# A change to a kernel

A Trainium2 kernel in Tile. Each change is traced through the code before it is run; then its result is given, and at the end why.

## The inputs

From the reference program:

~~~python
D_MODEL = 1024
BATCH = 1
SEQ = 256
DEPTH = 2
F32 = jnp.float32
CTX_LEN = 256
GRID_W = 64
HEAD_DIM = 64
GROUP_WIDTH = D_MODEL // 4
BLOCK = 128
NORM_EPS = 1e-6
ROPE_BASE = 10000.0
SWA_HEADS = GROUP_WIDTH // HEAD_DIM
SWA_KV_HEADS = SWA_HEADS // 2
WINDOW = 128
RET_HEADS = GROUP_WIDTH // HEAD_DIM
RET_CHUNK = 128
DIFF_HEADS = GROUP_WIDTH // HEAD_DIM
DIFF_DIM = HEAD_DIM // 2
LRU_WIDTH = GROUP_WIDTH
LRU_BLOCKS = 4
LRU_BLOCK = LRU_WIDTH // LRU_BLOCKS
CONV_WIDTH = 4
LRU_C = 8.0
D_FF = 2816
N_EXPERTS = 8
TOP_K = 2
D_FF_EXPERT = 3584
PROJ_WIDTHS = (
    SWA_HEADS * HEAD_DIM, SWA_KV_HEADS * HEAD_DIM, SWA_KV_HEADS * HEAD_DIM,
    RET_HEADS * HEAD_DIM, RET_HEADS * HEAD_DIM, RET_HEADS * HEAD_DIM, RET_HEADS * HEAD_DIM,
    DIFF_HEADS * 2 * DIFF_DIM, DIFF_HEADS * 2 * DIFF_DIM, DIFF_HEADS * HEAD_DIM,
    LRU_WIDTH, LRU_WIDTH)
D_IN = sum(PROJ_WIDTHS)
kernel_name = 'hybrid_parallel_heads_dit_block'
~~~

The reference program's inputs, by name, type and shape:

~~~text
x: float32 [1, 256, 1024]
c: float32 [1, 1024]
ctx: float32 [1, 256, 1024]
c_ctx: float32 [1024]
w_ada: float32 [2, 1024, 6144]
b_ada: float32 [2, 6144]
g_norm1: float32 [2, 1024]
g_norm2: float32 [2, 1024]
w_in: float32 [2, 1024, 2816]
w_out: float32 [2, 1024, 1024]
attn_sink: float32 [2, 4]
ret_decay_logit: float32 [2, 2, 4]
ret_gn: float32 [2, 256]
diff_lambda: float32 [2, 4, 32]
diff_gn: float32 [2, 256]
conv_w: float32 [2, 4, 256]
conv_b: float32 [2, 256]
lru_wa: float32 [2, 2, 4, 64, 64]
lru_ba: float32 [2, 2, 256]
lru_wx: float32 [2, 2, 4, 64, 64]
lru_bx: float32 [2, 2, 256]
lru_lambda: float32 [2, 2, 256]
ffn_w1: float32 [1, 1024, 2816]
ffn_w3: float32 [1, 1024, 2816]
ffn_w2: float32 [1, 2816, 1024]
moe_router: float32 [1, 1024, 8]
moe_w1: float32 [1, 8, 1024, 3584]
moe_w3: float32 [1, 8, 1024, 3584]
moe_w2: float32 [1, 8, 3584, 1024]
final_norm: float32 [1024]
~~~

## The kernel

This version passes the check below. Parts that the changes do not touch are left out, as marked.

~~~python
import math
from contextlib import ExitStack
import numpy as np
import concourse.bass as bass
import concourse.tile as tile
from concourse import mybir
F32 = mybir.dt.float32
F32R = mybir.dt.float32r
I32 = mybir.dt.int32
U32 = mybir.dt.uint32
AF = mybir.ActivationFunctionType
ALU = mybir.AluOpType
AX = mybir.AxisListType
PSUM = bass.MemoryType.PSUM
P = 128
D = 1024
KT = D // P
NL = 256
NT = 512
HD = 64
WINDOW = 128
EPS = 1e-6
FF = 2816
NF = FF // P
HF = NF // 2
NE = 8
FE = 3584
NCH = FE // 512
CAPS = ((128,), (128, 64), (128,), (128,), (128,), (64,), (64,), (64,))
BIG = {5: ((0, 2), (1, 5)), 6: ((2, 1), (3, 3), (4, 5)), 7: ((5, 1), (6, 4))}
OVER = tuple(sum(c) for c in CAPS)
NEG = -1e30
GELU_C = math.sqrt(2.0 / math.pi)
_LC = {}
# ... lines 35 to 43 left out
NCST = _off
_TA = {n: i * P for i, n in enumerate(("ident", "ones", "half", "r64", "r32"))}
NTA = P * len(_TA)
_TR = {n: i * P for i, n in enumerate(("iota", "iota64", "fold"))}
NTR = P * len(_TR)
NTS = P + 24
_TM = {"ma": 0, "mb": P, "cosA": 256, "sinA": 512, "cosR": 768, "sinR": 1024, "cosD": 1280, "sinD": 1536}
NTM = 1792
class Net:
    def __init__(self, ctx, tc, I, out):
        self.ctx, self.tc, self.nc, self.I, self.out = ctx, tc, tc.nc, I, out
        nc = self.nc
        self.uid = 0
        self.const = ctx.enter_context(tc.tile_pool(name="const", bufs=1))
        self.cst = self.const.tile([P, NCST], F32, name="cst")
        self.tab = self.const.tile([P, NTA], F32, name="tab")
        self.X = self.const.tile([P, KT, NT], F32, name="X")
        self.mod = [self.const.tile([P, 48, 2], F32, name=f"mod{l}") for l in range(2)]
        self.amp = [[self.const.tile([P, KT, 2], F32, name=f"amp{l}{i}") for i in range(2)] for l in range(2)]
        self.sc = self.const.tile([P, KT, 32], F32, name="sc")
# ... lines 64 to 68 left out
    def load_x(self):
        for h in range(2):
            self.nc.sync.dma_start(self.X[:, 4 * h:4 * h + 4], self.I["xT"][:, 4 * h:4 * h + 4])
    def nm(self, s):
        self.uid += 1
        return f"{s}_{self.uid}"
    def c(self, name, l=0, i=None, n=1):
        o, w = _LC[l, name]
        return self.cst[:, o:o + w] if i is None else self.cst[:, o + i:o + i + n]
    def t(self, name, n=P):
        if name in _TR:
            return self.tabr[:, _TR[name]:_TR[name] + n]
        return self.tab[:, _TA[name]:_TA[name] + n]
    def stile(self, tag, dt, base, i):
        n = self.nr[i]
        self.nr[i] += 1
        more = self.extra[1 + i] if self.extra else 0
        own = n % (base + more) >= base
        pool, bufs, t = (self.extra[0], more, tag + "x") if own else (self.stream, base, tag)
        return pool, dict(tag=t, bufs=bufs)
    def raw(self, src, n=2048):
        pool, kw = self.stile("raw", F32, 3, 0)
        t = pool.tile([P, 2048], F32, name=self.nm("raw"), **kw)
        self.nc.sync.dma_start(t[:, :n], src)
        return t
    def split(self, t, n=2048, step=1024):
        out = []
        for c in range(0, n, step):
            m = min(step, n - c)
            pool, kw = self.stile("w", F32R, 3, 1)
            hi = pool.tile([P, 1024], F32R, name=self.nm("whi"), **{**kw, "tag": kw["tag"] + "hi"})
            lo = pool.tile([P, 1024], F32R, name=self.nm("wlo"), **{**kw, "tag": kw["tag"] + "lo"})
            self.nc.scalar.activation(hi[:, :m], t[:, c:c + m], AF.Copy)
            self.nc.vector.tensor_sub(lo[:, :m], t[:, c:c + m], hi[:, :m].bitcast(F32))
            out.append((hi, lo))
        return out
    def weights(self, src, n=2048, step=1024):
        return self.split(self.raw(src, n), n, step)
    def to_parts(self, hi, lo, src):
        self.nc.scalar.activation(hi, src, AF.Copy)
        self.nc.vector.tensor_sub(lo, src, hi.bitcast(F32))
    def mm3(self, out, lhi, llo, rhi, rlo, first, last):
        mm = self.nc.tensor.matmul
        mm(out, llo, rhi, start=first, stop=False)
        mm(out, lhi, rlo, start=False, stop=False)
        mm(out, lhi, rhi, start=False, stop=last)
    def silu_c(self):
        nc = self.nc
        nc.vector.memset(self.sc, 0.0)
        cc = self.c("c")
        th = self.const.tile([P, 16], F32, name="thc")
        nc.scalar.activation(th, cc, AF.Tanh, scale=0.5)
        nc.vector.scalar_tensor_tensor(th, th, 1.0, cc, ALU.add, ALU.mult)
        nc.vector.tensor_scalar(self.sc[:, :, 0:2], th.rearrange("p (k s) -> p k s", s=2), 0.5, None, ALU.mult)
    def scratch(self, pool, bufs):
        return lambda name: pool.tile([P, 512], F32, tag="t", name=self.nm(name), bufs=bufs)
    def ada(self, l, g, scratch):
        nc = self.nc
        st = {}
        def step(k):
            if k == 0:
                st["ps"] = self.ps.tile([P, 512], F32, tag="ada", name=self.nm("ada"), bufs=1)
            w = self.raw(self.I["ada"][l, g, k])
            for j in range(4):
                nc.tensor.matmul(st["ps"][32 * j:32 * j + 32, :], self.sc[:, k, :], w[:, j * 512:(j + 1) * 512],
                                 start=k == 0, stop=k == KT - 1)
        def last():
            sb = scratch()("adas")
            nc.scalar.activation(sb, st["ps"], AF.Copy)
            pt = self.ps.tile([P, 512], F32, tag="tp", name=self.nm("adat"))
            for j in range(4):
                nc.tensor.transpose(pt[:, j * P:(j + 1) * P], sb[:, j * P:(j + 1) * P], self.t("ident"))
# ... lines 141 to 152 left out
    def tick(self, n=1):
        for _ in range(n):
            if self.bg:
                self.bg.pop(0)()
    def mcol(self, l, i, k, s):
        return self.mod[l][:, i * 8 + k, s:s + 1]
    def rstd(self, n, pool):
        nc = self.nc
        acc = pool("nacc")
        for k in range(KT):
            if k == 0:
                nc.scalar.activation(acc[:, :n], self.X[:, k, :n], AF.Square)
                continue
            sq = pool("nsq")
            nc.scalar.activation(sq[:, :n], self.X[:, k, :n], AF.Square)
            nc.vector.tensor_add(acc[:, :n], acc[:, :n], sq[:, :n])
        return self.inv_rms(acc, n, 1.0 / D, 1, pool)
    def inv_rms(self, sq, n, scale, halves, pool):
        nc = self.nc
# ... lines 172 to 174 left out
        pc = self.ps.tile([P, 512], F32, tag="tp", name=self.nm("nms"))
        for t in range(nt):
            nc.tensor.matmul(pc[:, t * halves:(t + 1) * halves], sq[:, t * P:(t + 1) * P], cols, start=True, stop=True)
        r = self.const.tile([P, 8], F32, tag="rs", name=self.nm("rs"), bufs=2)
        nc.scalar.activation(r[:, :nt * halves], pc[:, :nt * halves], AF.Sqrt, bias=self.c("eps"), scale=scale)
        nc.vector.reciprocal(r[:, :nt * halves], r[:, :nt * halves])
        pr = self.ps.tile([P, 512], F32, tag="tp", name=self.nm("nrb"))
        dg = pool("dg")
        for h in range(halves):
            for t in range(nt):
                i = t * halves + h
                if i % 4 == 0 and i:
                    dg = pool("dg")
                d = dg[:, (i % 4) * P:(i % 4 + 1) * P]
                nc.vector.tensor_scalar(d, self.t("ident"), r[:, i:i + 1], None, ALU.mult)
                nc.tensor.matmul(pr[h * w:(h + 1) * w, t * P:(t + 1) * P], self.t("ones", w), d, start=True, stop=True)
        return pr
    def norm_mod(self, l, i, n, pool, hhi, hlo, y):
        nc = self.nc
        r = self.rstd(n, pool)
        for k in range(KT):
            nc.vector.tensor_mul(y[:, k, :n], self.X[:, k, :n], r[:, :n])
            for s in range(n // NL):
                v = y[:, k, s * NL:(s + 1) * NL]
                a, b = self.amp[l][i][:, k, s:s + 1], self.mcol(l, 3 * i, k, s)
                if hhi is not None:
                    nc.scalar.activation(hhi[:, k, s * NL:(s + 1) * NL], v, AF.Identity, scale=a, bias=b)
                nc.vector.tensor_scalar(v, v, a, b, ALU.mult, ALU.add)
            if hhi is not None:
                nc.vector.tensor_sub(hlo[:, k, :n], y[:, k, :n], hhi[:, k, :n].bitcast(F32))
    def mixers(self, l):
        nc, tc, I = self.nc, self.tc, self.I
        full = l == 0
        nq = NT if full else NL
        with ExitStack() as cx:
            mp = cx.enter_context(tc.tile_pool(name=f"mix{l}", bufs=1))
            hhi = self.hp.tile([P, KT, NT], F32R, tag="hhi", name=f"hhi{l}")
            hlo = self.hp.tile([P, KT, NT], F32R, tag="hlo", name=f"hlo{l}")
            self.tm = mp.tile([P, NTM], F32, name=f"tm{l}")
            bd = mp.tile([P, 8, P], F32, name=f"bd{l}")
            self.mp = mp
            o = mp.tile([P, KT, NT], F32, name=f"o{l}")
# ... lines 217 to 223 left out
            cols = self.small(l)
            if not full:
                self.bg = self.route_start(l)
            def proj(w, i, n):
                hi, lo = w[i]
                ps = self.ps.tile([P, 512], F32, tag="mm", name=self.nm("pp"))
                for k in range(KT):
                    s = slice(k * P, (k + 1) * P)
                    self.mm3(ps[:, :n], hi[:, s], lo[:, s], hhi[:, k, :n], hlo[:, k, :n], k == 0, k == KT - 1)
                return ps
            def pair(j, n):
                w = self.weights(I["win"][l, j])
                self.tick()
                return [proj(w, i, n) for i in range(2)]
            V = mp.tile([P, 4, 640], F32, name=f"V{l}")
            mm = nc.tensor.matmul
            for ch in range(2):
                pv = [self.ps.tile([P, 512], F32, tag=t, name=self.nm("pv")) for t in ("mm", "mm", "sc", "sc")]
                for kh in range(2):
                    for q, (hi, lo) in enumerate(self.weights(I["winv"][l, ch, kh], 1280, 640)):
                        for tt in range(4):
                            ts = slice(tt * P, (tt + 1) * P)
                            for kk in range(2):
                                k = 4 * kh + 2 * q + kk
                                ws = slice(kk * 320, (kk + 1) * 320)
                                mm(pv[tt][:, :320], hhi[:, k, ts], lo[:, ws], start=k == 0, stop=False)
                                mm(pv[tt][:, :320], hhi[:, k, ts], hi[:, ws], start=False, stop=False)
                                mm(pv[tt][:, :320], hlo[:, k, ts], hi[:, ws], start=False, stop=k == KT - 1)
                for tt in range(4):
                    nc.scalar.activation(V[:, tt, ch * 320:(ch + 1) * 320], pv[tt][:, :320], AF.Copy)
            lx = [self.lru_in(l, j, ps) for j, ps in enumerate(pair(0, NT))]
            ly = [self.gelu_in(ps, nq) for ps in pair(1, nq)]
            for j in range(2):
                self.lru(l, j, lx[j], ly[j], bd, cols, o[:, 6 + j, :], full)
            dq = [self.rope(ps, nq, 32 ** -0.5, "D", "r32") for ps in pair(2, nq)]
            dk = [self.rope(ps, NT, 1.0, "D", "r32") for ps in pair(3, NT)]
            self.diff(l, dq, dk, V, cols, o, full)
            rq = [self.rope(ps, nq, 1.0, "R", "r64") for ps in pair(4, nq)]
            rk = [self.rope(ps, NT, HD ** -0.5, "R", "r64") for ps in pair(5, NT)]
            rg = [self.silu_in(ps, nq) for ps in pair(6, nq)]
            self.retention(l, rq, rk, rg, V, cols, o, full)
            aq = [self.rope(ps, nq, HD ** -0.5, "A", "r64") for ps in pair(7, nq)]
            w = self.weights(I["wink"][l], 1024)
            ak = self.rope(proj(w, 0, NT), NT, 1.0, "A", "r64")
            self.swa(l, aq, ak, V, cols, o, full)
            if l == 0:
                self.tick(18)
            ohi = self.hp.tile([P, KT, NT], F32R, tag="hhi", name=f"ohi{l}")
            olo = self.hp.tile([P, KT, NT], F32R, tag="hlo", name=f"olo{l}")
            for k in range(KT):
                self.to_parts(ohi[:, k, :nq], olo[:, k, :nq], o[:, k, :nq])
            for j in range(4):
                w = self.weights(I["wout"][l, j])
                for i in range(2):
                    m = 2 * j + i
                    hi, lo = w[i]
                    ps = self.ps.tile([P, 512], F32, tag="mm", name=self.nm("po"))
                    for k in range(KT):
                        s = slice(k * P, (k + 1) * P)
                        self.mm3(ps[:, :nq], hi[:, s], lo[:, s], ohi[:, k, :nq], olo[:, k, :nq], k == 0, k == KT - 1)
                    self.residual(l, 2, m, ps, nq)
                    if not full:
                        self.route_step(l, m)
            if not full:
                self.route(l)
    def residual(self, l, i, m, ps, n):
        for s in range(n // NL):
            sl = slice(s * NL, (s + 1) * NL)
            self.nc.vector.scalar_tensor_tensor(self.X[:, m, sl], ps[:, sl], self.mcol(l, i, m, s),
                                                self.X[:, m, sl], ALU.mult, ALU.add)
    SLOTS = dict(qk=10, a=8, p=5, pt=3, n=3, hn=2)
    def T(self, name, tag="a"):
        return self.mp.tile([P, 520], F32, tag=tag, name=self.nm(name), bufs=self.SLOTS[tag])[:, :512]
    def S(self, name, n=1, bufs=4):
        return self.mp.tile([P, n], F32, tag=f"s{n}", name=self.nm(name), bufs=bufs)
    def softplus_neg(self, out, z, n):
        nc = self.nc
        w = self.mp.tile([P, 5, n], F32, tag="spn", name=self.nm("spn"), bufs=2)
# ... lines 302 to 305 left out
        nc.scalar.activation(e, e, AF.Exp)
        nc.vector.tensor_scalar(s, e, 2.0, None, ALU.add)
        nc.vector.reciprocal(s, s)
        nc.vector.tensor_mul(s, s, e)
        nc.vector.tensor_mul(s2, s, s)
        nc.vector.tensor_scalar(q, s2, 2.0 / 17, 2.0 / 15, ALU.mult, ALU.add)
        for d in (13, 11, 9, 7, 5, 3, 1):
            nc.vector.tensor_mul(q, q, s2)
            nc.vector.tensor_scalar(q, q, 2.0 / d, None, ALU.add)
        nc.vector.tensor_mul(q, q, s)
        nc.vector.tensor_add(out, q, a)
    def small(self, l):
        nc, mp = self.nc, self.mp
        r = {}
        sp2 = mp.tile([P, 2, 4], F32, name=f"sp2{l}")
# ... lines 321 to 324 left out
        hb = mp.tile([P, 8], F32, name=f"hb{l}")
# ... lines 326 to 328 left out
        lg = mp.tile([P, 4, 8], F32, name=f"lg{l}")
# ... lines 330 to 334 left out
        lam = mp.tile([P, 4], F32, name=f"lam{l}")
        dl2 = mp.tile([P, 2, 32], F32, name=f"dl2{l}")
# ... lines 337 to 341 left out
        self.lam_init = 0.8 - 0.6 * math.exp(-0.3 * l)
        nc.vector.tensor_scalar(lam[:, 2:3], lam[:, 2:3], self.lam_init, None, ALU.add)
        r["lam"] = lam[:, 2:3]
        gn = mp.tile([P, 4], F32, name=f"gn{l}")
# ... lines 346 to 349 left out
    def decay(self, h, lg, dist):
        nc = self.nc
        dpos, dneg, dl = dist
        W = []
        a = self.T("wa")[:, :384]
        nc.vector.tensor_scalar(a, dpos, lg[:, 0, h:h + 1], None, ALU.mult)
        nc.vector.scalar_tensor_tensor(a, dneg, lg[:, 0, 4 + h:5 + h], a, ALU.mult, ALU.add)
        nc.scalar.activation(a, a, AF.Exp)
        nc.vector.scalar_tensor_tensor(a, dl, 0.0, a, ALU.is_equal, ALU.add)
        W.append(a)
        a = self.T("wa")[:, :384]
# ... lines 361 to 366 left out
    def tmv(self, name):
        return self.tm[:, _TM[name]:_TM[name] + NL]
    def rope(self, ps, n, scale, kind, rot):
        nc = self.nc
        q = self.T("rp", "qk")
        nc.scalar.activation(q[:, :n], ps[:, :n], AF.Copy, scale=scale)
        pr = self.ps.tile([P, 512], F32, tag="tp", name=self.nm("rot"))
        nc.tensor.matmul(pr[:, :NL], self.t(rot), q[:, :NL], start=True, stop=True)
        m = self.T("rm", "n")
        nc.vector.tensor_mul(m[:, :NL], pr[:, :NL], self.tmv("sin" + kind))
        nc.vector.tensor_mul(q[:, :NL], q[:, :NL], self.tmv("cos" + kind))
        nc.vector.tensor_add(q[:, :NL], q[:, :NL], m[:, :NL])
        return q
    def silu_in(self, ps, n):
        nc = self.nc
        g = self.T("sg", "qk")
        nc.scalar.activation(g[:, :n], ps[:, :n], AF.Tanh, scale=0.5)
        nc.vector.scalar_tensor_tensor(g[:, :n], g[:, :n], 1.0, ps[:, :n], ALU.add, ALU.mult)
        return g
    def gelu_in(self, ps, n):
        nc = self.nc
        y, z = self.T("gy"), self.T("gz", "n")
        nc.scalar.activation(y[:, :n], ps[:, :n], AF.Copy)
        nc.scalar.activation(z[:, :n], ps[:, :n], AF.Square)
        nc.vector.tensor_scalar(z[:, :n], z[:, :n], 0.044715, 1.0, ALU.mult, ALU.add)
        nc.vector.tensor_mul(z[:, :n], z[:, :n], y[:, :n])
        nc.scalar.activation(z[:, :n], z[:, :n], AF.Tanh, scale=GELU_C)
        nc.vector.scalar_tensor_tensor(y[:, :n], z[:, :n], 1.0, y[:, :n], ALU.add, ALU.mult)
        return y
    def lru_in(self, l, j, ps):
        nc = self.nc
        xp = self.mp.tile([P, 520], F32, tag="a", name=self.nm("xp"), bufs=self.SLOTS["a"])
# ... lines 399 to 404 left out
        w = self.c("convw", l)
        nc.vector.tensor_scalar(uv, xp[:, :, 0:256], w[:, 4 * j:4 * j + 1], self.c("convb", l, j), ALU.mult, ALU.add)
        for t in range(1, 4):
            nc.vector.scalar_tensor_tensor(uv, xp[:, :, t:t + 256], w[:, 4 * j + t:4 * j + t + 1], uv, ALU.mult, ALU.add)
        return u
    def lru(self, l, j, u, gl, bd, cols, o, full):
# ... lines 411 to 413 left out
        for d in range(2):
            th = []
            for g in range(2):
                ps = self.ps.tile([P, 512], F32, tag="mm", name=self.nm("gate"))
# ... lines 418 to 445 left out
    def head_rstd(self, y, n):
        nc = self.nc
        sq = self.T("hq", "hn")
        nc.scalar.activation(sq[:, :n], y[:, :n], AF.Square)
        return self.inv_rms(sq, n, 1.0 / HD, 2, lambda name: self.T(name, "n"))
    def transpose_p(self, p, nk):
        nc = self.nc
        pt = self.ps.tile([P, 512], F32, tag="tp", name=self.nm("ptp"))
        for i in range(nk):
            nc.tensor.transpose(pt[:, i * P:(i + 1) * P], p[:, i * P:(i + 1) * P], self.t("ident"))
        t = self.T("pt", "pt")
        nc.scalar.activation(t[:, :nk * P], pt[:, :nk * P], AF.Copy)
        return t
    def blocks(self, full):
        return [(0, 0, 4), (P, 0, 4)] + ([(2 * P, NL, 2), (3 * P, NL, 2)] if full else [])
    def pv(self, po, h, q0, k0, nk, pt, V, vcol):
        r = (h % 2) * HD
        for i in range(nk):
            self.nc.tensor.matmul(po[r:r + HD, q0:q0 + P], V[:, k0 // P + i, vcol:vcol + HD],
                                  pt[:, i * P:(i + 1) * P], start=i == 0, stop=i == nk - 1)
    def diff(self, l, q, k, V, cols, o, full):
        nc = self.nc
        n = NT if full else NL
        for j in range(2):
            po = self.ps.tile([P, 512], F32, tag="acc", name=self.nm("do"), bufs=1)
            for h in (2 * j, 2 * j + 1):
                for q0, k0, nk in self.blocks(full):
# ... lines 473 to 475 left out
                    for m in range(2):
                        r = (h % 2) * HD + 32 * m
                        ps = self.ps.tile([P, 512], F32, tag="sc", name=self.nm("ds"))
# ... lines 479 to 498 left out
    def swa(self, l, q, k, V, cols, o, full):
# ... lines 500 to 502 left out
        for j in range(2):
            po = self.ps.tile([P, 512], F32, tag="acc", name=self.nm("ao"), bufs=1)
            for h in (2 * j, 2 * j + 1):
                g = h // 2
                r = g * HD
                for bi, (q0, k0, nk) in enumerate(self.blocks(full)):
                    w = nk * P
                    ps = self.ps.tile([P, 512], F32, tag="sc", name=self.nm("as"))
# ... lines 511 to 528 left out
    def retention(self, l, q, k, g, V, cols, o, full):
# ... lines 530 to 536 left out
        for j in range(2):
            po = self.ps.tile([P, 512], F32, tag="acc", name=self.nm("ro"), bufs=1)
            for h in (2 * j, 2 * j + 1):
                r = (h % 2) * HD
                W = self.decay(h, cols["lg"], dist)
                for qs, keys in [(0, ((0, 0), (1, 0), (2, 1), (3, 1)))] + ([(NL, ((2, 0), (3, 0)))] if full else []):
                    for i, (kt, tb) in enumerate(keys):
                        if i % 2 == 0:
                            ps = self.ps.tile([P, 512], F32, tag="sc", name=self.nm("rs"))
# ... lines 546 to 551 left out
                        nc.tensor.matmul(po[r:r + HD, qs:qs + NL], V[:, kt, P + HD * h:P + HD * h + HD],
                                         sw[:, c:c + NL], start=i == 0, stop=i == len(keys) - 1)
            y = self.T("ry", "hn")
            nc.scalar.activation(y[:, :n], po[:, :n], AF.Copy)
            rs = self.head_rstd(y, n)
            nc.vector.tensor_mul(y[:, :n], y[:, :n], rs[:, :n])
            nc.vector.scalar_tensor_tensor(o[:, 2 + j, :n], y[:, :n], cols["gn"][:, j:j + 1], g[j][:, :n],
                                           ALU.mult, ALU.mult)
    def ffn(self, l):
        nc, I = self.nc, self.I
        with self.tc.tile_pool(name="ffn", bufs=1) as fp:
            hhi = self.hp.tile([P, KT, NT], F32R, tag="hhi", name="fhhi")
            hlo = self.hp.tile([P, KT, NT], F32R, tag="hlo", name="fhlo")
            self.extra = (fp, 2, 2)
            y = fp.tile([P, HF, NT], F32, tag="uhi", name="fy")
# ... lines 567 to 569 left out
            for hf in range(2):
                uhi = fp.tile([P, HF, NT], F32R, tag="uhi", name=f"uhi{hf}")
                ulo = fp.tile([P, HF, NT], F32R, tag="ulo", name=f"ulo{hf}")
                f = 0
                while f < HF:
                    nf = 2 if f == 0 else 1
                    w = [self.weights(I["ffn13"][hf * HF + f + i]) for i in range(nf)]
                    pss = [[self.ps.tile([P, 512], F32, tag=t, name=self.nm("pf")) for t in ("mm", "sc")] for _ in range(nf)]
                    todo = [(i, q, k) for i in range(nf) for q in range(2) for k in range(KT)]
                    if nf > 1 and hf == 0:
                        todo.sort(key=lambda x: x[2])
                    for i, q, k in todo:
# ... lines 582 to 584 left out
                    for i in range(nf):
                        u = fp.tile([P, NT], F32, tag="u", name=self.nm("u"), bufs=2)
# ... lines 587 to 591 left out
                for m in range(KT):
                    w = self.weights(I["ffn2"][hf, m], HF * P)
                    ps = self.ps.tile([P, 512], F32, tag=("mm", "sc")[m % 2], name=self.nm("pf2"))
# ... lines 595 to 600 left out
    def route_start(self, l):
        nc, rp = self.nc, self.rp
        st = self.rt = {}
        mk = st["mk"] = lambda name, shape, dt=F32: rp.tile(shape, dt, name=name)
        st["tab"] = mk("tabs", [P, NTS])
        st["rw"] = mk("rw", [P, KT, NE])
        nc.sync.dma_start(st["tab"], self.I["tabs"])
        nc.sync.dma_start(st["rw"], self.I["router"])
        bias = mk("rbias", [P, NE])
        def step(half):
            sh = self.T("sh", "n")
# ... lines 612 to 614 left out
            pt = self.ps.tile([P, 512], F32, tag="ada", name=self.nm("sht"), bufs=1)
            for i in range(4):
                nc.tensor.transpose(pt[:, i * P:(i + 1) * P], sh[:, i * P:(i + 1) * P], self.t("ident"))
            for tt in range(2):
                nc.scalar.activation(self.X[:, 4 * half:4 * half + 4, NL + tt * P:NL + (tt + 1) * P],
                                     pt.rearrange("p (k c) -> p k c", k=4), AF.Copy)
            pb = self.ps.tile([P, 512], F32, tag="ada", name=self.nm("shr"), bufs=1)
            for i in range(4):
# ... lines 623 to 629 left out
    def route_step(self, l, m):
        nc, st = self.nc, self.rt
        x = self.X[:, m, :NL]
        if m == 0:
            st["lg"] = [self.ps.tile([P, 512], F32, tag="tp", name=self.nm("lgt")) for _ in range(2)]
            st["zt"] = [self.ps.tile([P, 512], F32, tag=t, name=self.nm("zt"), bufs=n)
                        for t, n in (("sc", 2), ("sc", 2), ("acc", 1), ("ada", 1))]
            st["acc"] = self.T("racc", "hn")
        z = self.T("z")[:, :NL]
        nc.scalar.activation(z, x, AF.Copy, scale=self.amp[l][1][:, m, 0:1])
        sq = st["acc"] if m == 0 else self.T("rsq", "n")
        nc.scalar.activation(sq[:, :NL], x, AF.Square)
        if m == 0:
            nc.scalar.activation(self.S("rd"), sq[:, :1], AF.Sqrt)
        else:
            nc.vector.tensor_add(st["acc"][:, :NL], st["acc"][:, :NL], sq[:, :NL])
        for tt in range(2):
            zz = z[:, tt * P:(tt + 1) * P]
            nc.tensor.matmul(st["lg"][tt][:, :NE], zz, st["rw"][:, m], start=m == 0, stop=m == KT - 1)
            nc.tensor.transpose(st["zt"][2 * tt + m // 4][:, m % 4 * P:(m % 4 + 1) * P], zz, self.t("ident"))
    def route(self, l):
        nc, st = self.nc, self.rt
        mk = st["mk"]
        tab = st["tab"]
        upper, io8, low, over = tab[:, :P], tab[:, P:P + 8], tab[:, P + 8:P + 16], tab[:, P + 16:P + 24]
        ps = self.ps.tile([P, 512], F32, tag="mm", name=self.nm("rss"))
        for tt in range(2):
            nc.tensor.matmul(ps[:, tt:tt + 1], st["acc"][:, tt * P:(tt + 1) * P], self.t("ones", 1), start=True, stop=True)
        rs = mk("rrs", [P, 2])
        nc.scalar.activation(rs, ps[:, :2], AF.Sqrt, bias=self.c("eps"), scale=1.0 / D)
        nc.vector.reciprocal(rs, rs)
        M = mk("M", [P, 2, NE])
        gate = mk("gate", [P, 2, NE])
        T2 = range(2)
        lg, mx, fx, w, oh = ([mk(f"{n}{tt}", sh) for tt in T2] for n, sh in (
            ("lgt", [P, NE]), ("mx", [P, 8]), ("fx", [P, 8]), ("w", [P, 4]), ("oh", [P, 2, NE])))
        ix = [mk(f"ix{tt}", [P, 8], U32) for tt in T2]
        for tt in T2:
            nc.vector.scalar_tensor_tensor(lg[tt], st["lg"][tt][:, :NE], rs[:, tt:tt + 1], st["bias"], ALU.mult, ALU.add)
            nc.vector.max(mx[tt], lg[tt])
            nc.vector.max_index(ix[tt], mx[tt], lg[tt])
            nc.vector.tensor_copy(fx[tt], ix[tt])
            for i in range(2):
                nc.vector.tensor_scalar(oh[tt][:, i], io8, fx[tt][:, i:i + 1], None, ALU.is_equal)
            nc.vector.tensor_add(M[:, tt], oh[tt][:, 0], oh[tt][:, 1])
        ps = self.ps.tile([P, 512], F32, tag="mm", name="cnt")
        nc.tensor.matmul(ps[:, 0:8], upper, M[:, 0], start=True, stop=True)
        nc.tensor.matmul(ps[:, 8:16], upper, M[:, 1], start=True, stop=False)
        nc.tensor.matmul(ps[:, 8:16], self.t("ones"), M[:, 0], start=False, stop=True)
        nc.tensor.matmul(ps[:, 16:24], self.t("ones"), M[:, 0], start=True, stop=False)
        nc.tensor.matmul(ps[:, 16:24], self.t("ones"), M[:, 1], start=False, stop=True)
        pos = mk("pos", [P, 3, NE])
        nc.scalar.activation(pos.rearrange("p a e -> p (a e)"), ps[:, 0:24], AF.Copy)
        pm = mk("pm", [P, 2, NE])
        nc.vector.tensor_scalar(pm, M, -4096.0, 4096.0, ALU.mult, ALU.add)
        nc.vector.tensor_add(pm, pm, pos[:, :2])
        for tt in T2:
            for half in range(2):
                xs = self.X[:, 4 * half:4 * half + 4, NL + tt * P:NL + (tt + 1) * P]
                zt = st["zt"][2 * tt + half].rearrange("p (k c) -> p k c", k=4)
                nc.vector.scalar_tensor_tensor(xs, zt, rs[:, tt:tt + 1], xs, ALU.mult, ALU.add)
        for tt in T2:
            nc.vector.tensor_sub(w[tt][:, 0:1], mx[tt][:, 1:2], mx[tt][:, 0:1])
            nc.scalar.activation(w[tt][:, 1:2], w[tt][:, 0:1], AF.Exp)
            nc.vector.tensor_scalar(w[tt][:, 2:3], w[tt][:, 1:2], 1.0, None, ALU.add)
            nc.vector.reciprocal(w[tt][:, 2:3], w[tt][:, 2:3])
            nc.vector.tensor_mul(w[tt][:, 3:4], w[tt][:, 1:2], w[tt][:, 2:3])
            nc.vector.tensor_scalar(oh[tt][:, 0], oh[tt][:, 0], w[tt][:, 2:3], None, ALU.mult)
            nc.vector.scalar_tensor_tensor(gate[:, tt], oh[tt][:, 1], w[tt][:, 3:4], oh[tt][:, 0], ALU.mult, ALU.add)
        key, cmp, rank = mk("key", [P, NE]), mk("cmp", [P, NE, NE]), mk("rank", [P, NE])
        nc.vector.tensor_scalar(key, low, 1e-3, None, ALU.mult)
        nc.vector.tensor_add(key, key, pos[:, 2])
        kf = key.unsqueeze(1).to_broadcast([P, NE, NE])
        ke = key.unsqueeze(2).to_broadcast([P, NE, NE])
        nc.vector.tensor_tensor(cmp, kf, ke, ALU.is_gt)
        nc.vector.reduce_sum(rank, cmp, AX.X)
        perm = mk("perm", [P, NE, NE])
        nc.vector.tensor_tensor(perm, rank.unsqueeze(1).to_broadcast([P, NE, NE]),
                                io8.unsqueeze(2).to_broadcast([P, NE, NE]), ALU.is_equal)
        def by_slot(name, v):
            tmp = mk(name + "_t", [P, NE, NE])
            nc.vector.tensor_mul(tmp, perm, v.unsqueeze(1).to_broadcast([P, NE, NE]))
            r = mk(name, [P, NE])
            nc.vector.reduce_sum(r, tmp, AX.X)
            return r
        order = by_slot("order", io8)
        count = by_slot("count", pos[:, 2])
        self.oi, self.ci = mk("oi", [P, NE], I32), mk("ci", [P, NE + 1], I32)
        nc.vector.tensor_copy(self.oi, order)
        more = mk("more", [P, NE + 1])
        nc.vector.tensor_sub(more[:, :NE], count, over)
        nc.vector.tensor_scalar(more[:, :NE], more[:, :NE], 0.0, None, ALU.max)
        nc.vector.reduce_sum(more[:, NE:], more[:, :NE], AX.X)
        nc.vector.tensor_copy(self.ci, more)
        sp, sg = ([by_slot(f"{n}{tt}", v[:, tt]) for tt in T2] for n, v in (("sp", pm), ("sg", gate)))
        self.spos = [[pm[:, tt, 0:1] if q == 0 else sp[tt][:, q:q + 1] for q in range(NE)] for tt in T2]
        self.sgate = [[gate[:, tt, 0:1] if q == 0 else sg[tt][:, q:q + 1] for q in range(NE)] for tt in T2]
    def gather(self, s, base, width):
        nc, mo, aux = self.nc, self.mo, self.aux
        big = "b" if s == 1 else ""
        G = mo.tile([P, 2, P], F32, tag="G", name=self.nm("G"), bufs=2)
        GT = mo.tile([P, NL], F32R, tag="GT" + big, name=self.nm("GT"), bufs=2)
        sp = mo.tile([P, 4], F32, tag="sp" + big, name=self.nm("spb"), bufs=2)
        for tt in range(2):
            nc.vector.tensor_scalar(sp[:, tt:tt + 1], self.spos[tt][s], float(-base), None, ALU.add)
            nc.vector.tensor_scalar(G[:, tt], self.t("iota" if width == P else "iota64"), sp[:, tt:tt + 1], None,
                                    ALU.is_equal)
        pt = aux.tile([P, 512], F32, tag="x", name=self.nm("gt"))
        for tt in range(2):
            nc.tensor.transpose(pt[:, tt * P:(tt + 1) * P], G[:, tt], self.t("ident"))
        for tt in range(2):
            nc.tensor.matmul(pt[:, NL:NL + 1], G[:, tt], self.sgate[tt][s], start=tt == 0, stop=tt == 1)
        nc.vector.tensor_copy(GT, pt[:, :NL])
        nc.vector.tensor_copy(sp[:, 2:3], pt[:, NL:NL + 1])
        xs = [mo.tile([P, KT, P], F32R, tag=f"x{i}{big}{width if big else ''}", name=self.nm("xg"), bufs=1 if big else 2)
              for i in range(2 if width == P else 1)]
        nk = 512 // width
        for part in range(KT // nk):
            px = aux.tile([P, 512], F32, tag="x", name=self.nm("px"))
            for k in range(nk):
                kk = part * nk + k
                for tt in range(2):
                    nc.tensor.matmul(px[:, k * width:(k + 1) * width], self.X[:, kk, NL + tt * P:NL + (tt + 1) * P],
                                     G[:, tt, :width], start=tt == 0, stop=tt == 1)
            v = px.rearrange("p (k c) -> p k c", k=nk)
            sl = slice(part * nk, (part + 1) * nk)
            if width == P:
                self.to_parts(xs[0][:, sl], xs[1][:, sl], v)
            else:
                self.to_parts(xs[0][:, sl, :64], xs[0][:, sl, 64:], v)
        return xs, GT, sp[:, 2:3]
    def combine(self, l, n, y, GT, gc, last=False):
        nc, mo = self.nc, self.mo
        yg = mo.tile([P, 512], F32, tag="yg", name=self.nm("yg"), bufs=2)
        yh = mo.tile([P, 512], F32R, tag="yh", name=self.nm("yh"), bufs=2)
        yl = mo.tile([P, 512], F32R, tag="yl", name=self.nm("yl"), bufs=2)
        nc.scalar.activation(yg, y, AF.Copy, scale=gc)
        self.to_parts(yh, yl, yg)
        for m2 in range(2):
            pool, tag = (self.hpp, "h") if last else (self.aux, "x")
            pc = pool.tile([P, 512], F32, tag=tag, name=self.nm("pc"))
            for i in range(2):
                m = 2 * m2 + i
                ms = slice(m * P, (m + 1) * P)
                nc.tensor.matmul(pc[:, i * NL:(i + 1) * NL], yl[:, ms], GT, start=True, stop=False)
                nc.tensor.matmul(pc[:, i * NL:(i + 1) * NL], yh[:, ms], GT, start=False, stop=True)
            for i in range(2):
                self.residual(l, 5, 4 * n + 2 * m2 + i, pc[:, i * NL:(i + 1) * NL], NL)
    def up(self, expert, j, wi, kh, blocks, pss):
        mm = self.nc.tensor.matmul
        if kh == 0:
            pss += [self.hpp.tile([P, 512], F32, tag="h", name=self.nm("ph")) for _ in blocks]
        for q, (hi, lo) in enumerate(self.weights(self.I["moe"][expert, j, 2 * wi + kh])):
            for ps, (xs, *_) in zip(pss, blocks):
                for kk in range(2):
                    k = 4 * kh + 2 * q + kk
                    ws = slice(kk * 512, (kk + 1) * 512)
                    end = k == KT - 1
                    mm(ps, xs[0][:, k], lo[:, ws], start=k == 0, stop=False)
                    mm(ps, xs[0][:, k], hi[:, ws], start=False, stop=end and len(xs) == 1)
                    if len(xs) > 1:
                        mm(ps, xs[1][:, k], hi[:, ws], start=False, stop=end)
    def hidden(self, acts):
        nc, mo = self.nc, self.mo
        parts = []
        for a in acts:
            pt = self.hpp.tile([P, 512], F32, tag="h", name=self.nm("ht"))
            hh = mo.tile([P, 4, P], F32R, tag="hh", name=self.nm("hh"), bufs=3)
            if len(a) == 1:
                for i in range(4):
                    nc.tensor.transpose(pt[:, i * P:(i + 1) * P], a[0][:, i * P:(i + 1) * P], self.t("ident"))
                hl = mo.tile([P, 4, P], F32R, tag="hl", name=self.nm("hl"), bufs=2)
                self.to_parts(hh, hl, pt.rearrange("p (f c) -> p f c", f=4))
                parts.append((hh, hl))
            else:
                for q in range(2):
                    for i in range(4):
                        nc.tensor.matmul(pt[:, q * 256 + i * 64:q * 256 + (i + 1) * 64], a[q][:, i * P:(i + 1) * P],
                                         self.t("fold", 64), start=True, stop=True)
                m = mo.tile([P, 256], F32, tag="nm", name=self.nm("nm"), bufs=2)
                nc.scalar.activation(m, pt[:, :256], AF.Silu)
                nc.vector.tensor_mul(m, m, pt[:, 256:])
                self.to_parts(hh[:, :, :64], hh[:, :, 64:], m.rearrange("p (f c) -> p f c", f=4))
                parts.append((hh,))
        return parts
    def down(self, expert, j, n, parts, y, first, last):
        mm = self.nc.tensor.matmul
        ws = self.weights(self.I["moe"][expert, j, 4 + n])
        for b, hs in enumerate(parts):
            yn = y(b)
            for f in range(4):
                hi, lo = ws[f // 2]
                c = slice(f % 2 * 512, (f % 2 + 1) * 512)
                st, sp = first and f == 0, last and f == 3
                mm(yn, hs[0][:, f], lo[:, c], start=st, stop=False)
                mm(yn, hs[0][:, f], hi[:, c], start=False, stop=sp and len(hs) == 1)
                if len(hs) > 1:
                    mm(yn, hs[1][:, f], hi[:, c], start=False, stop=sp)
    def ytile(self):
        return self.yp.tile([P, 512], F32, tag="y", name=self.nm("y"))
    def slots(self, l, steps, order, caps, base=0):
        nc, mo = self.nc, self.mo
        state, todo = {}, None
        def start(s):
            if s not in order:
                order[s] = nc.values_load(self.oi[0:1, s:s + 1], engines=[mybir.EngineType.SP], min_val=0, max_val=NE - 1)
            if s not in state:
                state[s] = dict(blocks=[self.gather(s, base + b * P, w) for b, w in enumerate(caps[s])])
        def finish(todo, n):
            s, j, parts = todo
            st = state[s]
            if len(st["blocks"]) == 1:
                if j == n == 0:
                    st["y"] = [self.ytile() for _ in range(2)]
                self.down(order[s], j, n, parts, lambda b: st["y"][n], j == 0, j == NCH - 1)
                if j == NCH - 1:
                    self.combine(l, n, st["y"][n], *st["blocks"][0][1:], last=s == steps[-1][0])
                return
            ys = []
            def temp(b):
                ys.append(self.ytile())
                return ys[b]
            if j == n == 0:
                st["acc"] = [mo.tile([P, D], F32, tag="yacc", name=self.nm("yacc"), bufs=2) for _ in parts]
            self.down(order[s], j, n, parts, temp, True, True)
            for acc, y, b in zip(st["acc"], ys, st["blocks"]):
                c = acc[:, n * 512:(n + 1) * 512]
                if j == 0:
                    nc.vector.tensor_copy(c, y)
                else:
                    nc.vector.tensor_add(c, c, y)
                if j == NCH - 1:
                    self.combine(l, n, c, *b[1:])
        for i, (s, j) in enumerate(steps):
            start(s)
            blocks = state[s]["blocks"]
            acts = []
            if todo:
                todo = (*todo[:2], self.hidden(todo[2]))
            pss = []
            for kh in range(2):
                self.up(order[s], j, 0, kh, blocks, pss)
            for ps, b in zip(pss, blocks):
                a = mo.tile([P, 512], F32, tag="act", name=self.nm("act"), bufs=5)
                nc.scalar.activation(a, ps, AF.Silu if len(b[0]) > 1 else AF.Copy)
                acts.append([a])
            pss = []
            self.up(order[s], j, 1, 0, blocks, pss)
            if todo:
                finish(todo, 0)
            self.up(order[s], j, 1, 1, blocks, pss)
            for a, ps, b in zip(acts, pss, blocks):
                if len(b[0]) > 1:
                    nc.vector.tensor_mul(a[0], a[0], ps)
                else:
                    a.append(mo.tile([P, 512], F32, tag="act", name=self.nm("act"), bufs=5))
# ... lines 886 to 888 left out
            todo = (s, j, acts)
            if i + 3 < len(steps):
                start(steps[i + 3][0])
        todo = (*todo[:2], self.hidden(todo[2]))
        for n in range(2):
            finish(todo, n)
    def experts(self, cx, l):
        nc, tc = self.nc, self.tc
        pool = lambda name, bufs, **kw: cx.enter_context(tc.tile_pool(name=name, bufs=bufs, **kw))
        mo = self.mo = pool("moe", 1, reuse_waits="tile")
        self.extra = (mo, 3, 3)
        self.tabr = mo.tile([P, NTR], F32, name="tabr2")
        nc.sync.dma_start(self.tabr, self.I["tabr"])
        self.yp = pool("yp", 4, space=PSUM)
        self.hpp = pool("hpp", 3, space=PSUM)
        self.aux = pool("aux", 1, space=PSUM)
        order = {0: 0}
        steps = []
        for s in (0, 5, 2, 6, 3, 7, 4):
            mine = [(s, j) for j in range(NCH)]
            for i, at in BIG.get(s, ()):
                mine.insert(mine.index((s, at)), (1, i))
            steps += mine
        self.slots(l, steps, order, CAPS)
# ... lines 913 to 922 left out
    def finish(self):
        nc, mo = self.nc, self.mo
        pc = [self.ytile() for _ in range(2)]
        r = self.const.tile([P, 8], F32, tag="rs", name=self.nm("rs"), bufs=2)
        for k in range(0, KT, 2):
            sq = mo.tile([P, 512], F32, tag="act", name=self.nm("fq"), bufs=5)
            nc.scalar.activation(sq.rearrange("p (k n) -> p k n", k=2), self.X[:, k:k + 2, :NL], AF.Square)
            if k == 0:
                nc.scalar.activation(r[:, 4:5], sq[:, :1], AF.Sqrt)
            for i in range(2):
                for t in range(2):
                    o = i * NL + t * P
                    nc.tensor.matmul(pc[t][:, :1], sq[:, o:o + P], self.t("ones", 1), start=k + i == 0,
                                     stop=k + i == KT - 1)
        for t in range(2):
            nc.scalar.activation(r[:, t:t + 1], pc[t][:, :1], AF.Sqrt, bias=self.c("eps"), scale=1.0 / D)
        nc.vector.reciprocal(r[:, :2], r[:, :2])
        dg = mo.tile([P, 512], F32, tag="act", name=self.nm("fd"), bufs=5)
        pr = self.hpp.tile([P, 512], F32, tag="h", name=self.nm("fr"))
        for t in range(2):
            d = dg[:, t * P:(t + 1) * P]
            nc.vector.tensor_scalar(d, self.t("ident"), r[:, t:t + 1], None, ALU.mult)
            nc.tensor.matmul(pr[:, t * P:(t + 1) * P], self.t("ones"), d, start=True, stop=True)
        for k in range(0, KT, 2):
            o = mo.tile([P, 2, NL], F32, tag="act", name=self.nm("fo"), bufs=5)
            for i in range(2):
                nc.vector.scalar_tensor_tensor(o[:, i], self.X[:, k + i, :NL], self.c("final", 0, k + i), pr[:, :NL],
                                               ALU.mult, ALU.mult)
            nc.sync.dma_start(self.out[:, k:k + 2], o)
def backbone(ctx, tc, I, out, stop=None, dump=None):
    net = Net(ctx, tc, I, out)
    net.rp = ctx.enter_context(tc.tile_pool(name="route", bufs=1))
    net.stream = ctx.enter_context(tc.tile_pool(name="stream", bufs=2))
    with ExitStack() as a:
        pool = lambda name, bufs, **kw: a.enter_context(tc.tile_pool(name=name, bufs=bufs, **kw))
# ... lines 958 to 976 left out
def _feat(v, n):
    return np.ascontiguousarray(np.asarray(v).reshape(n, P).T)
def _constants():
    f = np.float32
    i = np.arange(P)
    tab = np.zeros((P, NTA), f)
# ... lines 983 to 1005 left out
    def put(name, ang, rep):
        tm[:, _TM["cos" + name]:][:, :NL] = np.tile(np.cos(ang).astype(f).T, (rep, 1))
        tm[:, _TM["sin" + name]:][:, :NL] = np.tile(np.sin(ang).astype(f).T, (rep, 1))
    def axial(dim):
        row = np.repeat(np.arange(NL // 64, dtype=f), 64)
        col = np.tile(np.arange(64, dtype=f), NL // 64)
        n = dim // 4
        inv = (f(10000.0) ** (-np.arange(n, dtype=f) / f(n))).astype(f)
        return np.concatenate([row[:, None] * inv, col[:, None] * inv], axis=-1)
# ... lines 1015 to 1029 left out
    def put(l, name, v):
        o, w = _LC[l, name]
        cst[:, o:o + w] = v
# ... lines 1033 to 1088 left out
def kernel(**inputs):
# ... lines 1090 to 1092 left out
    arrays, I = {}, {}
    for name, v in layout(inputs).items():
        arrays[f"in_{name}"] = v
        I[name] = nc.dram_tensor(f"in_{name}", v.shape, mybir.dt.from_np(v.dtype), kind="ExternalInput").ap()
    out = nc.dram_tensor("out_0", (P, KT, NL), F32, kind="ExternalOutput").ap()
# ... lines 1098 to 1103 left out
~~~

## The check

Each version is built for the chip and then run in the instruction-level simulator with its race detector on. The run must end, and the outputs must be finite and agree with the reference within bounds. A version can fail by a data race, a semaphore race, a deadlock, NaN or inf, wrong values, a read of memory that it has not written, or a refusal by the build. The simulator fills memory that was never written with NaN and refuses most reads of bytes that still belong to an earlier tile. Tile gives a tile its slot at its first write; tiles of one tag take their slots in the order in which the code first writes them, while other ready work may be reordered; a deadlock over slots is found when the kernel is built.

## Change 1, to the kernel above

~~~diff
--- before.py
+++ after.py
@@ -281,10 +281,11 @@
                     for k in range(KT):
                         s = slice(k * P, (k + 1) * P)
                         self.mm3(ps[:, :nq], hi[:, s], lo[:, s], ohi[:, k, :nq], olo[:, k, :nq], k == 0, k == KT - 1)
+                    if not full and m:
+                        self.route_step(l, m - 1)
                     self.residual(l, 2, m, ps, nq)
-                    if not full:
-                        self.route_step(l, m)
             if not full:
+                self.route_step(l, KT - 1)
                 self.route(l)
     def residual(self, l, i, m, ps, n):
         for s in range(n // NL):
@@ -651,7 +652,7 @@
         nc, st = self.nc, self.rt
         mk = st["mk"]
         tab = st["tab"]
-        upper, io8, low, over = tab[:, :P], tab[:, P:P + 8], tab[:, P + 8:P + 16], tab[:, P + 16:P + 24]
+        upper, io8 = tab[:, :P], tab[:, P:P + 8]
         ps = self.ps.tile([P, 512], F32, tag="mm", name=self.nm("rss"))
         for tt in range(2):
             nc.tensor.matmul(ps[:, tt:tt + 1], st["acc"][:, tt * P:(tt + 1) * P], self.t("ones", 1), start=True, stop=True)
@@ -683,11 +684,13 @@
         pm = mk("pm", [P, 2, NE])
         nc.vector.tensor_scalar(pm, M, -4096.0, 4096.0, ALU.mult, ALU.add)
         nc.vector.tensor_add(pm, pm, pos[:, :2])
+        late = mk("late", [P, 2])
         for tt in T2:
+            nc.vector.scalar_tensor_tensor(late[:, tt:tt + 1], M[:, tt, 0:1], 0.0, rs[:, tt:tt + 1], ALU.mult, ALU.add)
             for half in range(2):
                 xs = self.X[:, 4 * half:4 * half + 4, NL + tt * P:NL + (tt + 1) * P]
                 zt = st["zt"][2 * tt + half].rearrange("p (k c) -> p k c", k=4)
-                nc.vector.scalar_tensor_tensor(xs, zt, rs[:, tt:tt + 1], xs, ALU.mult, ALU.add)
+                nc.vector.scalar_tensor_tensor(xs, zt, late[:, tt:tt + 1], xs, ALU.mult, ALU.add)
         for tt in T2:
             nc.vector.tensor_sub(w[tt][:, 0:1], mx[tt][:, 1:2], mx[tt][:, 0:1])
             nc.scalar.activation(w[tt][:, 1:2], w[tt][:, 0:1], AF.Exp)
@@ -696,6 +699,13 @@
             nc.vector.tensor_mul(w[tt][:, 3:4], w[tt][:, 1:2], w[tt][:, 2:3])
             nc.vector.tensor_scalar(oh[tt][:, 0], oh[tt][:, 0], w[tt][:, 2:3], None, ALU.mult)
             nc.vector.scalar_tensor_tensor(gate[:, tt], oh[tt][:, 1], w[tt][:, 3:4], oh[tt][:, 0], ALU.mult, ALU.add)
+        st["lists"] = M, pos, pm, gate
+        self.spos, self.sgate = ([[v[:, tt, 0:1]] for tt in T2] for v in (pm, gate))
+    def rank(self):
+        nc, st = self.nc, self.rt
+        mk, tab = st["mk"], st["tab"]
+        io8, low, over = tab[:, P:P + 8], tab[:, P + 8:P + 16], tab[:, P + 16:P + 24]
+        M, pos, pm, gate = st["lists"]
         key, cmp, rank = mk("key", [P, NE]), mk("cmp", [P, NE, NE]), mk("rank", [P, NE])
         nc.vector.tensor_scalar(key, low, 1e-3, None, ALU.mult)
         nc.vector.tensor_add(key, key, pos[:, 2])
@@ -721,10 +731,11 @@
         nc.vector.tensor_scalar(more[:, :NE], more[:, :NE], 0.0, None, ALU.max)
         nc.vector.reduce_sum(more[:, NE:], more[:, :NE], AX.X)
         nc.vector.tensor_copy(self.ci, more)
-        sp, sg = ([by_slot(f"{n}{tt}", v[:, tt]) for tt in T2] for n, v in (("sp", pm), ("sg", gate)))
-        self.spos = [[pm[:, tt, 0:1] if q == 0 else sp[tt][:, q:q + 1] for q in range(NE)] for tt in T2]
-        self.sgate = [[gate[:, tt, 0:1] if q == 0 else sg[tt][:, q:q + 1] for q in range(NE)] for tt in T2]
-    def gather(self, s, base, width):
+        for n, v, at in (("sp", pm, self.spos), ("sg", gate, self.sgate)):
+            for tt in range(2):
+                r = by_slot(f"{n}{tt}", v[:, tt])
+                at[tt] += [r[:, q:q + 1] for q in range(1, NE)]
+    def gather(self, s, base, width, first=False):
         nc, mo, aux = self.nc, self.mo, self.aux
         big = "b" if s == 1 else ""
         G = mo.tile([P, 2, P], F32, tag="G", name=self.nm("G"), bufs=2)
@@ -734,18 +745,12 @@
             nc.vector.tensor_scalar(sp[:, tt:tt + 1], self.spos[tt][s], float(-base), None, ALU.add)
             nc.vector.tensor_scalar(G[:, tt], self.t("iota" if width == P else "iota64"), sp[:, tt:tt + 1], None,
                                     ALU.is_equal)
-        pt = aux.tile([P, 512], F32, tag="x", name=self.nm("gt"))
-        for tt in range(2):
-            nc.tensor.transpose(pt[:, tt * P:(tt + 1) * P], G[:, tt], self.t("ident"))
-        for tt in range(2):
-            nc.tensor.matmul(pt[:, NL:NL + 1], G[:, tt], self.sgate[tt][s], start=tt == 0, stop=tt == 1)
-        nc.vector.tensor_copy(GT, pt[:, :NL])
-        nc.vector.tensor_copy(sp[:, 2:3], pt[:, NL:NL + 1])
         xs = [mo.tile([P, KT, P], F32R, tag=f"x{i}{big}{width if big else ''}", name=self.nm("xg"), bufs=1 if big else 2)
               for i in range(2 if width == P else 1)]
         nk = 512 // width
         for part in range(KT // nk):
-            px = aux.tile([P, 512], F32, tag="x", name=self.nm("px"))
+            pool, tag = (aux, "x") if part == 0 or not first else (self.hpp, "h")
+            px = pool.tile([P, 512], F32, tag=tag, name=self.nm("px"))
             for k in range(nk):
                 kk = part * nk + k
                 for tt in range(2):
@@ -757,6 +762,13 @@
                 self.to_parts(xs[0][:, sl], xs[1][:, sl], v)
             else:
                 self.to_parts(xs[0][:, sl, :64], xs[0][:, sl, 64:], v)
+        pt = aux.tile([P, 512], F32, tag="x", name=self.nm("gt"))
+        for tt in range(2):
+            nc.tensor.transpose(pt[:, tt * P:(tt + 1) * P], G[:, tt], self.t("ident"))
+        for tt in range(2):
+            nc.tensor.matmul(pt[:, NL:NL + 1], G[:, tt], self.sgate[tt][s], start=tt == 0, stop=tt == 1)
+        nc.vector.tensor_copy(GT, pt[:, :NL])
+        nc.vector.tensor_copy(sp[:, 2:3], pt[:, NL:NL + 1])
         return xs, GT, sp[:, 2:3]
     def combine(self, l, n, y, GT, gc, last=False):
         nc, mo = self.nc, self.mo
@@ -831,10 +843,12 @@
         nc, mo = self.nc, self.mo
         state, todo = {}, None
         def start(s):
+            if s and len(self.spos[0]) == 1:
+                self.rank()
             if s not in order:
                 order[s] = nc.values_load(self.oi[0:1, s:s + 1], engines=[mybir.EngineType.SP], min_val=0, max_val=NE - 1)
             if s not in state:
-                state[s] = dict(blocks=[self.gather(s, base + b * P, w) for b, w in enumerate(caps[s])])
+                state[s] = dict(blocks=[self.gather(s, base + b * P, w, not state and not base) for b, w in enumerate(caps[s])])
         def finish(todo, n):
             s, j, parts = todo
             st = state[s]
~~~

### Trace

1. The diff, hunk by hunk.
- `mixers`: `route_step(l, m - 1)` now follows the matmuls of `po` for m and precedes `residual(l, 2, m, ...)`; `route_step(l, 7)` follows the loop. Touches PSUM tags mm, tp, sc, acc, ada and `X`.
- `route` head: `low` and `over` are no longer sliced here.
- `route` middle: new tile `late` [P, 2], used in place of `rs` as the scalar of the `xs` update.
- `route` tail: it ends after `gate`; `spos` and `sgate` hold one entry each; the ranking moves to a new method `rank`.
- `rank` tail: `by_slot` results are appended to `spos[tt]` and `sgate[tt]`.
- `gather`: new argument `first`; the `pt` block (aux, tag "x") moves after the `px` loop; `px` of part 1 may come from `hpp`, tag "h".
- `start`: calls `rank()` once, and passes `not state and not base`.

2. Does `route_step` still read an updated `X`? It reads `self.X[:, m, :NL]`. With `nq` = 256, `residual(l, 2, m, ...)` writes `X[:, m, 0:256]`. Trip m=0 traces po0, then residual 0. Trip m=1 traces po1, route_step(0), residual 1. Trip m=4 traces route_step(3), residual 4. Trip m=7 traces route_step(6), residual 7, and route_step(7) follows the loop. Each step is traced after the residual of its own index, all eight indices occur once, and the read-after-write is tracked through the tile.

3. PSUM slots in that loop. The bufs of pool `ps` lie in left-out lines; `pv` holds two "mm" and two "sc" tiles at once, and `zt` asks for `("sc", 2)`. `route_step(0)` takes lg×2 (tp), zt×4 (sc, sc, acc, ada). With mm at 2 that is 2+2+2+1+1 = 8 banks, the same tags as before. Can po(m) wait on something traced after it? po1 takes the second mm slot. po2 needs the slot of po0, freed by residual 0. On TensorE the order is po(m), route_step(m-1), po(m+1); po(m+1) needs residual(m-1), which depends only on po(m-1). `route_step` writes no "mm" tile, so the chain points backwards only. The scratch tags "a", "n" and "hn" keep their relative order.

4. Accumulation in `lg`. `start=m == 0, stop=m == KT - 1` use the step's own index, still 0 to 7 in order. Each `lg[tt]` is its own tile and so its own bank; the po groups between them sit in mm banks. The Trainium skill, page "PSUM — Partial Sum Buffer", states that a first matmul clears the written-bits only in the bank that holds its output, so the open groups survive.

5. `late`. `scalar_tensor_tensor(late, M[:, tt, 0:1], 0.0, rs[:, tt:tt+1], mult, add)` gives M·0 + rs. `M[:, tt]` is the sum of two `is_equal` results, finite, and is written in the earlier T2 loop; `rs` is written by Sqrt and reciprocal. So `late` equals `rs` exactly. Both inputs are SBUF [P, 1] from partition 0, one quadrant start. The `xs` update keeps one PSUM input (`zt`) and an SBUF pointer scalar. Column tt is written just before its two reads, under the same name.

6. When does `rank` run? `spos` = [[pm[:,0,0:1]], [pm[:,1,0:1]]], length 1. Steps begin (0,0)…(0,6); for s=5, `BIG` inserts (1,0) before (5,2) and (1,1) before (5,5), so index 7 is (5,0). `start(0)` skips `rank` since `s` is 0, and `order` has 0, so `self.oi` is not read; `gather(0, ...)` uses `spos[tt][0]`. At i=4, `start(steps[7][0])` is `start(5)`: `rank()` runs first, sets `oi` and `ci`, and extends the lists. `at[tt] += [...]` changes the inner list in place: 1 + 7 = 8 entries, index q ↔ `r[:, q:q+1]`, as before. `values_load(self.oi[0:1, 5:6])` comes next. Later calls see length 8 and skip it. Readers of `ci` in lines 913 to 922 are left out, but they follow the first `slots` call.

7. Are the operands of `rank` alive there? `mk` allocates from `rp`, entered on the outer `ctx` in `backbone`, so it is open during `experts`. `tab`, `M`, `pos`, `pm` and `gate` come from `mk` with distinct names and nothing writes them after `route`. `rank` uses only VectorE and SBUF, not `self.mp` or `self.ps`. Names key, cmp, rank, perm, order, count, oi, ci, more, sp0/1, sg0/1 are unchanged; `late` adds 8 bytes a partition plus padding. The tiles of `rank` are now first written while pool `moe`, opened later, is live. How the builder sizes `rp` is not printed; each of these tags has one tile and waits on no earlier one.

8. The `first` path. `not state and not base` is evaluated before `state[s]` is assigned, so it holds only for s=0, base 0, where `CAPS[0]` is (128,): nk = 4, two parts. Part 0 takes aux "x", part 1 takes `hpp` "h", shape [P, 512] F32 like the other "h" tiles. Order on "h" (3 slots): px1, then `ph` (wi=0), `ph` (wi=1), then at i=1 `ht`, the fourth tile, which needs one freed. px1 is freed by its `to_parts`, which waits only on its own matmuls. No cycle forms. The overflow call to `slots` is left out; with a nonzero base the flag is false, and otherwise the same pattern applies.

9. The moved `pt` block on aux (one slot). New order for s=0: px0, pt. For width 128 otherwise: px0, px1, pt. For width 64: nk = 8, one px, then pt. Each tile needs the previous one read by `to_parts` or the copies. Can `to_parts` block on an `xs` slot? `xs` has 2 slots per tag: x0 is used in order by s = 0, 5, 2, 6…; s=2 starts at i=13 (index 16), long after s=0 ended at index 6. s=6 starts three steps before index 23, after s=5 ended at 15. `GT` and `sp` (2 slots) are freed by `combine`, which also takes aux "x": `combine` of s=0 is traced at i=7, before gather(2) at i=13 writes its `GT`. For s=1 the two blocks fill the two "GTb" slots. The move shifts the `GT` write only within one `gather`, and no `combine` lies between old and new position.

10. Values in `pt`. `G` is not rewritten between its build and the transposes. Transposes fill columns 0:256, then the matmul with `start=tt == 0` opens column 256; clearing bits leaves the transposed data intact. `GT` reads 0:256, `sp[:, 2:3]` reads column 256, all written. `G` stays live until the sgate matmul; with 2 slots, the next-but-one gather waits on that, backwards in trace order. ScalarE and VectorE both read `px` in one bank in `to_parts`; the subtraction reads `hi`, so it follows the activation.

11. Weighing. No fault was found that is certain or schedule-dependent in the printed lines. The riskiest new access is `values_load(self.oi[0:1, s:s + 1])` and `spos[tt][s]` for s > 0, closed by `if s and len(self.spos[0]) == 1: self.rank()` standing ahead of both in `start`. A smaller risk is late allocation from `rp`, which printed lines do not show failing. The version is expected to pass.

Verdict before the run: it passes the check (chance of passing: 85 in 100).

### Result

The version passed the check.

## Why change 1 passed

A near version deadlocked:

~~~text
DeadlockException: Deadlock detected!
Tile sp0_7534 (needed by I-7535, InstTensorReduce from kernel.py::723) is waiting for a slot of tag 'sp0' (without tag= or offset=, a tile's tag is its name) of pool 'route' (bufs=1); all of that tag's slots are held by sp0_7493.
Tile sp1_7538 (needed by I-7539, InstTensorReduce from kernel.py::723) is waiting for a slot of tag 'sp1' (without tag= or offset=, a tile's tag is its name) of pool 'route' (bufs=1); all of that tag's slots are held by sp1_7497.
[cut]
~~~

From that version to this one:

~~~diff
--- before.py
+++ after.py
@@ -844,5 +844,5 @@
         state, todo = {}, None
         def start(s):
-            if len(state) == 1 and not base:
+            if s and len(self.spos[0]) == 1:
                 self.rank()
             if s not in order:
~~~

The weak place is `rank`. It now runs from `start`, which each step of `slots` calls up to twice. Its tiles come from `mk` without `tag=`, and the message states the rule: a tile's tag is then its name, and pool 'route' has `bufs=1`. So the tiles of a second call of `rank` wait for those of the first.

`if s and len(self.spos[0]) == 1` ensures that `rank` is traced only once. It first holds at i=4, in `start(steps[7][0])`, slot 5. `at[tt] += [...]` then grows the list from 1 to 8 entries, and the test fails afterwards.

The near version tested `len(state) == 1 and not base`. That holds for every `start` from the look-ahead at i=0 to `start(5)` at i=4: nine calls by hand count. A repeated call creates another `sp0`, and the message shows sp0_7534 waiting for the slot held by sp0_7493, and likewise for `sp1`. The waiting InstTensorReduce is the `reduce_sum` in `by_slot`: counting back from the hunk that starts at line 731 places it at line 723, the line the message names. The holder is likely the first call's tile: `spos[tt][1..7]` still points into it, so it is released only after the last `gather` reads it. Those gathers likely wait on expert work that needs the last call's `self.oi`; the cut message does not show the whole cycle.

The near version gave no program. This version passed in the simulator; a chip was not run.

The trace in hindsight. Steps 6 and 7 decided it: "Later calls see length 8 and skip it", so each tag of `rank` in pool 'route' has one tile. Step 11 named the right guard, but for placing `rank` before its readers; the near run shows the guard also matters for running `rank` once.

One clause of step 9 is false: `xs` does not have 2 slots for every tag, since `bufs=1 if big else 2` gives the tags of s=1 one slot each. In the printed `slots` call each of those tags has a single tile, so the verdict is unaffected.

Step 3 inferred two "mm" slots from left-out lines. Steps 6 and 8 rested on the left-out `ci` readers and overflow call, and step 9 partly on the left-out lines of `slots`. The pass settles these for the build, and for the simulator on the paths that it ran, along with step 7's doubt about writing `rp` tiles while `moe` is live.

To carry over. When code that creates named tiles in a `bufs=1` pool moves behind a condition in a helper called many times, run the condition through every call, look-ahead calls included. Confirm it holds exactly once, or that no access to the first tile depends on the second or on work behind it, since a second tile of that name, with no `tag=`, `offset=` or `bufs=` of its own, waits until every access to the first is done.
